# A change to a kernel

A Trainium2 kernel in Tile for eight cores. Each change is traced through the code before it is run; then its result is given, and at the end why.

## The inputs

From the reference program:

~~~python
D_MODEL = 1024
BATCH = 1
SEQ = 256
DEPTH = 2
HEAD_DIM = 64
BLOCK = 128
WINDOW = 128
A_Q_HEADS = 8
A_KV_HEADS = 2
A_GROUP = A_Q_HEADS // A_KV_HEADS
B_HEADS = 4
B_V_DIM = 2 * HEAD_DIM
D_FF = 2816
RMS_EPS = 1e-6
NEG_INF = -1e30
A_Q_COLS = A_Q_HEADS * HEAD_DIM
A_KV_COLS = A_KV_HEADS * HEAD_DIM
B_QK_COLS = B_HEADS * 2 * HEAD_DIM
B_V_COLS = B_HEADS * B_V_DIM
IN_COLS = A_Q_COLS + 2 * A_KV_COLS + 2 * B_QK_COLS + B_V_COLS
MIX_WIDTH = A_Q_COLS + B_V_COLS
SPLITS = list(np.cumsum([A_Q_COLS, A_KV_COLS, A_KV_COLS, B_QK_COLS, B_QK_COLS]))
kernel_name = "hybrid_swa_sink_diffattn_alibi_macaron"
_drawn_inputs = setup_float32
def setup_float32(seed: int = 0) -> dict:
    key = jax.random.key(0)
    ks = jax.random.split(key, 24)
    f32 = jnp.float32
    def nrm(k, shape, scale):
        return jax.random.normal(k, shape, f32) * scale
    def gain(k, shape):
        return 1.0 + 0.02 * jax.random.normal(k, shape, f32)
    return {
        "x": jax.random.normal(ks[0], (BATCH, SEQ, D_MODEL), f32),
        "ffn1_norm": gain(ks[1], (DEPTH, D_MODEL)),
        "ffn1_w_gate": nrm(ks[2], (DEPTH, D_MODEL, D_FF), D_MODEL ** -0.5),
        "ffn1_w_up": nrm(ks[3], (DEPTH, D_MODEL, D_FF), D_MODEL ** -0.5),
        "ffn1_w_down": nrm(ks[4], (DEPTH, D_FF, D_MODEL), D_FF ** -0.5),
        "mix_norm": gain(ks[5], (DEPTH, D_MODEL)),
        "w_in": nrm(ks[6], (DEPTH, D_MODEL, IN_COLS), D_MODEL ** -0.5),
        "sink": nrm(ks[7], (DEPTH, A_Q_HEADS), 0.5),
        "lam_q1": nrm(ks[8], (DEPTH, HEAD_DIM), 0.1),
        "lam_k1": nrm(ks[9], (DEPTH, HEAD_DIM), 0.1),
        "lam_q2": nrm(ks[10], (DEPTH, HEAD_DIM), 0.1),
        "lam_k2": nrm(ks[11], (DEPTH, HEAD_DIM), 0.1),
        "diff_subln": gain(ks[12], (DEPTH, B_V_DIM)),
        "w_out": nrm(ks[13], (DEPTH, MIX_WIDTH, D_MODEL), MIX_WIDTH ** -0.5),
        "ffn2_norm": gain(ks[14], (DEPTH, D_MODEL)),
        "ffn2_w_gate": nrm(ks[15], (DEPTH, D_MODEL, D_FF), D_MODEL ** -0.5),
        "ffn2_w_up": nrm(ks[16], (DEPTH, D_MODEL, D_FF), D_MODEL ** -0.5),
        "ffn2_w_down": nrm(ks[17], (DEPTH, D_FF, D_MODEL), D_FF ** -0.5),
        "final_norm": gain(ks[18], (D_MODEL,)),
    }
def setup_float32(seed=0):
    import zlib
    import numpy as np
    out = dict(_drawn_inputs(seed))
    spreads = {}
    factors = {'ffn1_norm': 4.012,
     'sink': 47.0,
     'lam_q1': 2.725,
     'diff_subln': 18.475,
     'ffn2_norm': 5.64,
     'final_norm': 8.422,
     'lam_k2': 4.095}
    for name, (base, spread) in spreads.items():
        noise = np.random.default_rng([zlib.crc32(name.encode()), seed]).standard_normal(out[name].shape)
        drawn = base * np.exp(spread * noise) if base else spread * noise
        out[name] = __import__('jax').numpy.asarray(drawn.astype(out[name].dtype))
    for name, factor in factors.items():
        out[name] = (out[name] * factor).astype(out[name].dtype)
    return out
def setup_inputs():
    return {k: jnp.asarray(v).astype(jnp.bfloat16) for k, v in setup_float32(0).items()}
~~~

## The kernel

This version passes the check below.

~~~python
from contextlib import ExitStack
import numpy as np
import ml_dtypes
import concourse.bass as bass
from concourse import mybir
GROUPS = [list(range(8))]
M8 = ("core_a", "core_b", "hbm")
BF, F32, I32 = mybir.dt.bfloat16, mybir.dt.float32, mybir.dt.int32
ACT = mybir.ActivationFunctionType
OP = mybir.AluOpType
AX = mybir.AxisListType
ENG = mybir.EngineType
EPS = 1e-6
LAM_INIT = [0.8 - 0.6 * float(np.exp(-0.3 * l)) for l in range(2)]
NK = (257, 256)
EV_OWN = {"ffn": 0, "mix": 1}
FW = (128, 128, 96)
def input_shard_spec():
    spec = {"x": (None, M8, None)}
    for n in ("ffn1", "ffn2"):
        spec[n + "_w_gate"] = (None, None, M8)
        spec[n + "_w_up"] = (None, None, M8)
        spec[n + "_w_down"] = (None, M8, None)
    return spec
def _tables():
    bf = ml_dtypes.bfloat16
    pos = np.array([r * 32 + h * 16 + t for h in range(2) for r in range(8) for t in range(16)])
    dist = np.abs(pos[:, None] - pos[None, :]).astype(np.float32)
    bias = np.zeros((8, 128, 4, 256), np.float32)
    for c in range(8):
        sa, sb = 2.0 ** (-(c + 1)), 2.0 ** (-2.0 * (c // 2 + 1))
        for h in range(2):
            d = dist[h * 128:(h + 1) * 128]
            bias[c, :, h] = np.where(d <= 128, -sa * d, -1e30)
            rows = d[(c % 2) * 64:(c % 2) * 64 + 64]
            bias[c, :, 2 + h] = -sb * np.concatenate([rows, rows])
    eye = np.eye(128, dtype=np.float32)
    sel = np.tile(np.eye(16, dtype=np.float32), (8, 1))
    pair = np.tile(np.eye(64, dtype=np.float32), (2, 1))
    cst = np.concatenate([eye, sel * 0.5, sel, pair], axis=1)
    return cst.astype(bf), bias.reshape(8, 128, 1024).astype(bf)
EARLY, LOAD = 900.0, 1000.0
WARM = (24, 0.5, 0.075)
class Plan:
    HOP = {"PE": 0.2}
    SELF = {"DVE": 0.12, "ACT": 0.15}
    def __init__(self):
        self.n = []
    def op(self, eng, cost, fn, deps=(), rank=0.0, lag=0.0, rel=0.0, warm=None):
        self.n.append((eng, cost, fn, [d for d in deps if d is not None], rank, lag, rel, warm))
        return len(self.n) - 1
    def schedule(self, busy):
        n = self.n
        users = [[] for _ in n]
        left = [len(x[3]) for x in n]
        for i, x in enumerate(n):
            for d in x[3]:
                users[d].append(i)
        ready = [x[6] for x in n]
        avail, free, order = {}, {}, []
        for i, x in enumerate(n):
            free.setdefault(x[0], 0.0)
            if left[i] == 0:
                avail.setdefault(x[0], []).append(i)
        while True:
            best = None
            for e, lst in avail.items():
                if lst:
                    t = max(free[e], min(ready[i] for i in lst))
                    if best is None or t < best[0]:
                        best = (t, e)
            if best is None:
                break
            t, e = best
            slack = 0.3 if e == "X" else 0.0
            i = min((i for i in avail[e] if ready[i] <= t + (slack if n[i][4] < LOAD else 0.0)), key=lambda i: (n[i][4], i))
            t = max(t, ready[i])
            if e == "X" and n[i][4] >= LOAD:
                hit = [b + (1.3 if wide else 0.7) for b, wide in busy
                       if b - n[i][1] - (0.3 if wide else 0.05) < t < b + (1.3 if wide else 0.7)]
                if hit:
                    for j in avail[e]:
                        if n[j][4] >= LOAD:
                            ready[j] = max(ready[j], max(hit))
                    continue
            avail[e].remove(i)
            gap = t - free[e]
            free[e] = t + n[i][1]
            order.append((t, i, gap))
            for u in users[i]:
                hop = self.HOP.get(e, 0.14) if n[u][0] != e else self.SELF.get(e, 0.0)
                ready[u] = max(ready[u], t + n[i][1] + n[i][5] + hop)
                left[u] -= 1
                if left[u] == 0:
                    avail.setdefault(n[u][0], []).append(u)
        assert len(order) == len(n)
        return order
    def run(self):
        n = self.n
        busy = []
        for _ in range(3):
            order = self.schedule(busy)
            busy = [(t, n[i][2].wide) for t, i, _ in order if n[i][0] == "X" and n[i][4] < EARLY and hasattr(n[i][2], "wide")]
        done = []
        for t, i, gap in sorted(order):
            eng, cost, fn, _, rank, _, _, warm = n[i]
            if eng == "X" and rank >= EARLY:
                gate = [d for d in done if d[0] <= t - 1.15]
                near = rank >= LOAD and any(t < b < t + 2.5 for b, _ in busy)
                fn(max(gate, key=lambda d: d[0])[1] if gate else None, 1.2 if near else 2.4)
            elif warm:
                fn(min(warm[0], int(max(0.0, gap - warm[1]) / warm[2])))
            else:
                ins = fn()
                if eng in ("DVE", "ACT") and ins is not None:
                    done.append((t + cost, ins))
def kernel(tc, ins, outs):
    nc = tc.nc
    out = outs[0]
    cst_np, bias_np = _tables()
    cst_d = nc.inline_tensor(cst_np, name="cst_tab")
    bias_d = nc.inline_tensor(bias_np, name="bias_tab")
    with ExitStack() as st:
        st.enter_context(tc.manual_schedule(engines={ENG.SP, ENG.PE, ENG.Activation, ENG.DVE}))
        wp = st.enter_context(tc.sbuf_pool(name="w", bufs=1))
        sb = st.enter_context(tc.sbuf_pool(name="sb", bufs=2))
        ps = st.enter_context(tc.psum_pool(name="ps", bufs=1))
        xo = wp.tile([16, 2, 1024], BF, name="xo")
        nc.scalar.preload_act_table_set("natural_log_exp_and_others")
        nc.sync.dma_start(out=xo[:], in_=ins["x"][0].rearrange("(h t) d -> t h d", h=2))
        cst = wp.tile([128, cst_np.shape[1]], BF, name="cst")
        nc.sync.dma_start(out=cst[:], in_=cst_d[:])
        gains_r = [wp.tile([16, 128], BF, name="gains_r0"), wp.tile([40, 128], BF, name="gains_r1")]
        nc.sync.dma_start(out=gains_r[0][:], in_=ins["ffn1_norm"].rearrange("l d -> (l d)").rearrange("(k p) -> k p", p=128))
        ident = cst[:, 0:128]
        sel = {0.5: cst[:, 128:144], 1.0: cst[:, 144:160]}
        pair = cst[:, 160:224]
        ones_d = wp.tile([128, 128], BF, name="ones_d")
        ones_v = wp.tile([128, 128], BF, name="ones_v")
        nc.vector.memset(ones_d[:], 1 / 1024.0)
        nc.vector.memset(ones_v[:], 1 / 128.0)
        ones_d, ones_v = ones_d[:], ones_v[:]
        subg_r = wp.tile([2, 128], BF, name="subg_r")
        warm_t = wp.tile([128, 128], BF, name="warm_t")
        nc.vector.memset(warm_t[:], 0.0)
        eps_t = wp.tile([128, 1], F32, name="eps_t")
        nc.vector.memset(eps_t[:], EPS)
        one32 = wp.tile([1, 1], F32, name="one32")
        nc.vector.memset(one32[:], 1.0)
        pads = []
        W = {}
        P = Plan()
        loaded = {}
        nload = [0]
        inflight = []
        def load(key, cost, dst, src):
            def f(gate, ahead=2.4):
                left, depth = 2.2 if early else ahead, 0
                while left > 0 and depth < min(6, len(inflight)):
                    depth += 1
                    left -= inflight[-depth][1]
                i = nc.sync.dma_start(out=dst, in_=src)
                for g in (None if early else gate, inflight[-depth][0] if left <= 0 or depth == 6 else None):
                    if g is not None:
                        tc.add_manual_dep(i.ins, g.ins.name,
                                          mybir.DependencyInfo(mybir.DependencyClass.Sync, mybir.DependencyReason.DATA),
                                          reason="pace the loads")
                inflight.append((i, cost))
            early = key[:2] == (0, "ffn1") or key[:2] == (0, "mix") and key[2] != "out"
            if len(inflight) < 5:
                f(None)
                loaded[key] = pre
            else:
                nload[0] += 1
                loaded[key] = P.op("X", cost, f, [pre], (EARLY if early else LOAD) + nload[0], lag=0.9)
        pre = P.op("X", 4.55, lambda: None, lag=0.9)
        def queue_ffn(l, nm):
            wg = wp.tile([128, 8, 352], BF, name=f"wg{l}{nm}")
            wu = wp.tile([128, 8, 352], BF, name=f"wu{l}{nm}")
            wd = wp.tile([128, 3, 1024], BF, name=f"wd{l}{nm}")
            for src, dst in ((nm + "_w_gate", wg), (nm + "_w_up", wu)):
                for k0 in range(0, 8, 2):
                    load((l, nm, src[-2:]), 0.55, dst[:, k0:k0 + 2, :],
                         ins[src][l, k0 * 128:(k0 + 2) * 128, :].rearrange("(k p) f -> p k f", p=128))
            for f, fw in enumerate(FW):
                load((l, nm, "wn"), 0.75, wd[0:fw, f, :], ins[nm + "_w_down"][l, f * 128:f * 128 + fw, :])
            W[l, nm] = (wg, wu, wd)
        def queue_mix(l):
            wi = wp.tile([128, 8, 576], BF, name=f"wi{l}")
            src = ins["w_in"][l].rearrange("(k p) c -> p k c", p=128)
            for dst0, n, off in ((0, 64, spid * 64), (64, 64, 512 + (spid // 4) * 64),
                                 (128, 128, 768 + (spid // 2) * 128), (256, 128, 1280 + (spid // 2) * 128),
                                 (384, 64, 640 + (spid // 4) * 64), (448, 128, 1792 + (spid // 2) * 128)):
                kn = 512 // n // (1 + l)
                for k0 in range(0, 8, kn):
                    load((l, "mix", "in" if dst0 < 384 else "iv"), 0.73 / (1 + l), wi[:, k0:k0 + kn, dst0:dst0 + n], src[:, k0:k0 + kn, bass.ds(off, n)])
            if l == 0:
                load("bias", 0.8, bias[:], bias_d[bass.ds(spid, 1), :, :].rearrange("o p (a b) -> p (o a) b", a=4))
            wo = wp.tile([128, 2, 1024], BF, name=f"wo{l}")
            pads.append(wo[64:128, 0, :])
            load((l, "mix", "out"), 0.4, wo[0:64, 0, :], ins["w_out"][l, bass.ds(spid * 64, 64), :])
            load((l, "mix", "out"), 0.8, wo[:, 1, :], ins["w_out"][l, bass.ds(512 + (spid // 2) * 128, 128), :])
            W[l, "mix"] = (wi, wo)
        queue_ffn(0, "ffn1")
        spid = nc.sync.partition_id()
        bias = wp.tile([128, 4, 256], BF, name="bias")
        sink_b = wp.tile([128, 2], BF, name="sink_b")
        lam_r = wp.tile([1, 4, 2, 64], BF, name="lam_r")
        smalls = []
        def small(dst, src):
            smalls.append((dst, src))
        for r0, n, src in ((0, 16, "mix_norm"), (16, 16, "ffn2_norm"), (32, 8, "final_norm")):
            v = ins[src] if n == 8 else ins[src].rearrange("l d -> (l d)")
            nc.gpsimd.dma_start(out=gains_r[1][r0:r0 + n, :], in_=v.rearrange("(k p) -> k p", p=128))
        nc.gpsimd.dma_start(out=subg_r[:], in_=ins["diff_subln"][:, :])
        for i, n in enumerate(("lam_q1", "lam_q2", "lam_k1", "lam_k2")):
            small(lam_r[:, i, :, :], ins[n][:, :].unsqueeze(0))
        queue_mix(0)
        queue_ffn(0, "ffn2")
        queue_ffn(1, "ffn1")
        queue_mix(1)
        queue_ffn(1, "ffn2")
        gains = wp.tile([128, 56], F32, name="gains")
        G_AT = [0, 16, 32, 8, 24, 40, 48]
        subg = wp.tile([128, 2], F32, name="subg")
        q_a, q_bd, o_a, o_b = [], [], [], []
        k_a = wp.tile([128, 2, 128], BF, name="k_a")
        k_b = wp.tile([128, 2, 128], BF, name="k_b")
        pads.append(k_a[:])
        for h in range(2):
            for lst, nm in ((q_a, "q_a"), (q_bd, "q_bd"), (o_a, "o_a"), (o_b, "o_b")):
                t = wp.tile([128, 128], BF, name=f"{nm}{h}")
                pads.append(t[:])
                lst.append(t)
        vpid = nc.vector.partition_id()
        mm = nc.tensor.matmul
        def psb(h, tag, nm, shape):
            return ps.tile(shape, F32, name=nm, tag=f"{tag}{h}")
        def warmers(ap, n, start=True):
            for _ in range(n):
                mm(ap, lhsT=warm_t[:], rhs=warm_t[:], start=start, stop=True, skip_group_check=True)
        def rows_to_cols(part):
            n = (16, 40, 2)[part]
            rows = (*gains_r, subg_r)[part]
            S = {}
            def f():
                S["p"] = psb(1, "x0" if part else "x2", f"gp{part}", [128, 512])
                mm(S["p"][:, 0:n], lhsT=rows[:], rhs=ident[0:n, 0:n], start=True, stop=True)
            def g():
                if part < 2:
                    nc.vector.tensor_copy(gains[:, 16 * part:16 * part + n], S["p"][:, 0:n])
                else:
                    for l in range(2):
                        nc.vector.tensor_scalar(subg[:, l:l + 1], S["p"][:, l:l + 1], 1.0 - LAM_INIT[l], None, OP.mult)
            return f, g
        def transpose_rows(part, rank, **kw):
            f, g = rows_to_cols(part)
            return P.op("DVE", 0.2, g, [P.op("PE", 0.1, f, rank=rank, **kw)], rank)
        wt = []
        def warm0(n):
            def f():
                if not wt:
                    wt.append(psb(1, "x0", "warm0", [128, 128]))
                warmers(wt[0][:], n)
            return f
        P.op("PE", 2.3, warm0(13), rank=-2)
        gains0 = transpose_rows(0, -1, rel=2.3)
        cvec = [wp.tile([128, 1], F32, name=f"cv{l}") for l in range(2)]
        lam_p = wp.tile([1, 2, 2, 64], F32, name="lam_p")
        lam_s = wp.tile([1, 2, 2], F32, name="lam_s")
        lam_d = wp.tile([1, 2], F32, name="lam_d")
        ones_r = wp.tile([1, 128], F32, name="ones_r")
        lam_ps = []
        def lam_mul():
            nc.vector.memset(ones_r[:], 1.0)
            for cv in cvec:
                nc.vector.memset(cv[0:64, :], 1.0)
            return nc.vector.tensor_tensor(lam_p[:], lam_r[:, 0:2], lam_r[:, 2:4], OP.mult)
        def lam_sum():
            return nc.vector.tensor_reduce(lam_s[:], lam_p[:], AX.X, OP.add)
        def lam_exp():
            return nc.scalar.activation(lam_s[:], lam_s[:], ACT.Exp)
        def lam_dif():
            return nc.vector.tensor_tensor(lam_d[:], lam_s[:, 1], lam_s[:, 0], OP.subtract)
        def lam_col(tile):
            lam_ps.append(tile[:, 258:260])
            mm(lam_ps[0], lhsT=ones_r[:], rhs=lam_d[:], start=True, stop=True, skip_group_check=True)
        def lam_cv():
            for l in range(2):
                i = nc.vector.tensor_scalar(cvec[l][64:128, :], lam_ps[0][64:128, l:l + 1], -LAM_INIT[l], None, OP.add)
            return i
        def rsqrt(out_ap, v, parts=128):
            nc.scalar.activation(out_ap, v, ACT.Ln, bias=eps_t[0:parts])
            return nc.scalar.activation(out_ap, out_ap, ACT.Exp, scale=-0.5)
        xres = [None, None]
        sent = []
        step = [0, 0]
        gos = {}
        def exchange(h, dst, src, pat, rank, deps, kind="s", cost=0.73):
            stream = f"{kind}{h}{step[h] % 2}"
            def f():
                st2 = ExitStack()
                if sent:
                    st2.enter_context(tc.issue_after(sent[-1].ins))
                with st2, tc.collective(replica_groups=GROUPS, shared_outs=[dst()[:]], sems=1, stream=stream) as cc:
                    (r,) = cc.sems
                    inc = cc.remote_dma_broadcast_einops(dst()[:], src(), remote_sem=r, **pat)
                    cc.wait_inc(r, inc, acquire=[dst()[:]])
                    sent.append(cc.last_trigger)
            f.wide = kind != "r" and step[h] in ((2, 5) if kind == "c" else (3, 6))
            go = P.op("POOL", 0.05, lambda: None, deps, rank, lag=0.2)
            gos[kind, h] = go
            return P.op("X", cost, f, [go], rank, lag=0.15)
        def owner(h, T, prev, selm, kdim, rank, last=False, after=()):
            i = step[h]
            step[h] += 1
            S = {}
            get_rc = T["rc"]
            def res_mm():
                S["w"] = psb(h, "x0", f"wt{h}_{i}", [128, 128])[:]
                S["own"] = psb(h, "own", f"own{h}_{i}", [128, 512])
                for n, r in enumerate(xres[h]):
                    mm(S["own"][:, 0:128], lhsT=ident, rhs=r[:], start=(n == 0), stop=False, skip_group_check=True)
            def own_mm(n=0):
                if i == 0:
                    S["own"] = psb(h, "own", f"own{h}_{i}", [128, 512])
                own = S["own"]
                warmers(S.get("w"), n)
                rc = get_rc()
                for k in range(8):
                    mm(own[:, k * 16:(k + 1) * 16], lhsT=rc[0:kdim, k * 128:(k + 1) * 128], rhs=selm,
                       start=(i == 0), stop=True, skip_group_check=True)
            def xg():
                S["xg"] = sb.tile([128, 8, 16], BF, name=f"xg{h}_{i}", tag=f"xg{h}")
                if not last:
                    T["ev"] = sb.tile([128, 8, 128], BF, name=f"ev{h}_{i}", tag=f"ev{h}")
                return nc.vector.tensor_tensor(S["xg"][:], S["own"][:, 0:128].rearrange("p (k t) -> p k t", k=8),
                                               gains[:, G_AT[i]:G_AT[i] + 8].unsqueeze(2).to_broadcast([128, 8, 16]), OP.mult)
            def square():
                S["sq"] = sb.tile([128, 128], BF, name=f"sq{h}_{i}", tag=f"sq{h}")
                return nc.scalar.activation(S["sq"][:], S["own"][:, 0:128], ACT.Square)
            def hi():
                S["hi"] = sb.tile([128, 128], BF, name=f"hi{h}_{i}", tag=f"hi{h}")
                return nc.scalar.copy(S["hi"][:], S["own"][:, 0:128])
            def lo():
                xres[h] = [S["hi"]]
                if i:
                    xres[h].append(sb.tile([128, 128], BF, name=f"lo{h}_{i}", tag=f"lo{h}"))
                    return nc.vector.tensor_tensor(xres[h][1][:], S["own"][:, 0:128], S["hi"][:], OP.subtract)
            def ssq(n=0):
                warmers(S.get("w"), n)
                for k in range(8):
                    sqk = S["sq"][:, k * 16:(k + 1) * 16]
                    if last:
                        mm(S["own"][0:16, 128:129], lhsT=sqk, rhs=ones_d[:, 0:1], start=(k == 0), stop=(k == 7), skip_group_check=True)
                    else:
                        mm(S["own"][:, 128:144], lhsT=ones_d, rhs=sqk, start=(k == 0), stop=(k == 7), skip_group_check=True)
            if i:
                n_res = P.op("PE", 0.13, res_mm, [T["evac"], T["res"]], rank)
                n_own = P.op("PE", 0.2, own_mm, [prev, n_res], rank, warm=(24, 0.15, 0.07))
            else:
                n_own = P.op("PE", 0.2, own_mm, [], rank, rel=2.3)
            n_xg = P.op("DVE", 0.2, xg, [n_own, gains0 if i in (0, 3) else gains1[0]], rank)
            n_sq = P.op("ACT", 0.17, square, [n_own, n_xg], rank)
            n_ssq = P.op("PE", 0.2, ssq, [n_sq], rank, warm=(8, 0.05, 0.07) if i else None)
            if (h, i) == (1, 0):
                P.op("PE", 0.45, warm0(4), [n_own], 0.5)
                P.op("PE", 0.6, warm0(10), [n_ssq], 1.5)
            if last:
                def trans():
                    S["fin"] = sb.tile([16, 1024], BF, name=f"fin{h}", tag=f"fin{h}", bufs=1)
                    S["f"] = [psb(h, "x0", f"f0{h}", [128, 512]), psb(h, "x1", f"f1{h}", [128, 512])]
                    for k in range(8):
                        mm(S["f"][k // 4][0:16, (k % 4) * 128:(k % 4 + 1) * 128], lhsT=S["xg"][:, k, :], rhs=ident,
                           start=True, stop=True, skip_group_check=True)
                def rs():
                    S["rs"] = sb.tile([16, 1], F32, name=f"rs{h}_{i}", tag=f"rsl{h}")
                    return rsqrt(S["rs"][:], S["own"][0:16, 128:129], 16)
                def ev0():
                    nc.scalar.activation(S["fin"][:, 0:512], S["f"][0][0:16, :], ACT.Copy, scale=S["rs"][:])
                def ev1():
                    nc.vector.tensor_scalar(S["fin"][:, 512:1024], S["f"][1][0:16, :], S["rs"][:], None, OP.mult)
                n_tr = P.op("PE", 0.5, trans, [n_xg, n_ssq], rank)
                n_rs = P.op("ACT", 0.4, rs, [n_ssq], rank)
                n_e0 = P.op("ACT", 0.57, ev0, [n_rs, n_tr], rank)
                n_e1 = P.op("DVE", 0.66, ev1, [n_rs, n_tr], rank)
                T["all"] = wp.tile([16, 8, 1024], BF, name=f"all{h}")
                n_x = exchange(h, lambda: T["all"], lambda: S["fin"][:], {"repeat": "R p f -> S p R f"}, rank, [n_e0, n_e1])
                def store():
                    nc.sync.dma_start(out=out[0].rearrange("(r h t) d -> h t r d", r=8, h=2)[h], in_=T["all"][:])
                return P.op("SP", 0.4, store, [n_x], rank)
            def rs():
                S["rs"] = sb.tile([128, 16], F32, name=f"rs{h}_{i}", tag=f"rs{h}")
                T["RS"] = sb.tile([128, 8, 16], F32, name=f"RS{h}_{i}", tag=f"RS{h}")
                return rsqrt(S["rs"][:], S["own"][:, 128:144])
            n_rs = P.op("ACT", 0.42, rs, [n_ssq], rank)
            n_hi = P.op("ACT", 0.17, hi, [n_own, n_rs], rank)
            n_lo = P.op("DVE", 0.2, lo, [n_hi], rank + 2.4)
            T["res"] = n_lo
            n_x = exchange(h, lambda: T["ev"], lambda: S["xg"][:].rearrange("p k t -> p (k t)"),
                           {"repeat": "R p f -> S p R f"}, rank, [n_xg, *after])
            T["n_rs"] = exchange(h, lambda: T["RS"], lambda: S["rs"][:], {"repeat": "R p f -> S p R f"}, rank, [n_rs], "r", 0.2)
            return n_x
        def rs_column(h, T, tile, deps, rank):
            def f():
                mm(tile()[:, 256:257], lhsT=T["RS"][0:1].rearrange("p a b -> p (a b)"), rhs=one32[0:1, 0:1], start=True, stop=True, skip_group_check=True)
            def g():
                T["rsc"] = sb.tile([128, 1], F32, name=f"rsc{h}_{step[h]}_{rank}", tag=f"rsc{h}")
                return nc.vector.tensor_copy(T["rsc"][:], tile()[:, 256:257])
            return P.op("DVE", 0.07, g, [P.op("PE", 0.15, f, deps + [T["n_rs"]], rank)], rank)
        def scatter(h, T, y0, y1, rank, kind, scaled=None):
            i = step[h]
            S = {}
            def ys():
                if "ys" not in S:
                    S["ys"] = sb.tile([128, 1024], BF, name=f"ys{h}_{i}", tag=f"ys{h}")
                    T["rcv"] = sb.tile([128, 1024], BF, name=f"rc{h}_{i}", tag=f"rc{h}")
                return S["ys"]
            def e0():
                if scaled:
                    return nc.vector.tensor_scalar(ys()[:, 0:512], T["y"][0][:], T["rsc"][:], None, OP.mult)
                return nc.vector.tensor_copy(ys()[:, 0:512], T["y"][0][:])
            def e1():
                return nc.scalar.activation(ys()[:, 512:1024], T["y"][1][:], ACT.Copy, scale=T["rsc"][:] if scaled else 1.0)
            n0 = P.op("DVE", 0.64, e0, [y0] + ([scaled] if scaled else []), rank)
            n1 = P.op("ACT", 0.52, e1, [y1] + ([scaled] if scaled else []), rank)
            T["evac"] = n1 if EV_OWN[kind] else n0
            T["rc"] = lambda: T["rcv"]
            return exchange(h, lambda: T["rcv"], lambda: S["ys"][:], {"rearrange": "R (S t) f -> S (R t) f"}, rank, [n0, n1], "c")
        def xk(T, k):
            return T["ev"][:, :, k * 16:(k + 1) * 16]
        def ffn(h, l, nm, T, prev, rank):
            wg, wu, wd = W[l, nm]
            S = {}
            bank = {("g", 0): "x0", ("g", 1): "x1", ("g", 2): "x2", ("u", 0): "own", ("u", 1): "x0", ("u", 2): "x1"}
            def gu(which, w, f, part):
                def fn(n=0):
                    if part == 0:
                        S[which, f] = psb(h, bank[which, f], f"{which}{f}{h}{l}{nm}", [128, 512])
                        warmers(S[which, f][:, 256:384], n)
                    fw = FW[f]
                    for k in range(part * 4, part * 4 + 4):
                        mm(S[which, f][0:fw, 0:128], lhsT=w[:, k, f * 128:f * 128 + fw], rhs=xk(T, k), start=(k == 0), stop=(k == 7))
                return fn
            def sig(f, stage):
                def fn():
                    fw = FW[f]
                    if stage == 0:
                        S["e", f] = sb.tile([128, 128], F32, name=f"e{h}{l}{nm}{f}", tag=f"e{h}{f}", bufs=1)
                        S["a", f] = sb.tile([128, 128], F32, name=f"a{h}{l}{nm}{f}", tag=f"a{h}{f}", bufs=1)
                        S["h", f] = sb.tile([128, 128], BF, name=f"h{h}{l}{nm}{f}", tag=f"h{h}{f}")
                    e, a = S["e", f][0:fw], S["a", f][0:fw]
                    if stage == 0:
                        return nc.vector.tensor_tensor(a, S["g", f][0:fw, 0:128], T["RS"][0:fw].rearrange("p a b -> p (a b)"), OP.mult)
                    if stage == 1:
                        return nc.scalar.activation(e, a, ACT.Exp, scale=-1.0)
                    if stage == 2:
                        return nc.vector.tensor_scalar(e, e, 1e18, None, OP.min)
                    if stage == 3:
                        return nc.scalar.activation(e, e, ACT.Ln, bias=1.0)
                    if stage == 4:
                        return nc.scalar.activation(e, e, ACT.Exp, scale=-1.0)
                    if stage == 5:
                        return nc.vector.tensor_tensor(a, a, e, OP.mult)
                    return nc.vector.tensor_tensor(S["h", f][0:fw], S["u", f][0:fw, 0:128], a, OP.mult)
                return fn
            def down(n, f):
                def fn():
                    if f == 0:
                        T.setdefault("y", [None, None])[n] = psb(h, ("own", "x2")[n], f"y{n}{h}{l}{nm}", [128, 512])
                    fw = FW[f]
                    mm(T["y"][n][:], lhsT=S["h", f][0:fw], rhs=wd[0:fw, f, n * 512:(n + 1) * 512], start=(f == 0), stop=(f == 2))
                return fn
            act, hm, gs = [], [], []
            ws = [loaded[l, nm, x] for x in ("te", "up", "wn")]
            for f in range(3):
                extra = []
                for part in range(2):
                    first = f == 0 and part == 0
                    prev = P.op("PE", 0.265, gu("g", wg, f, part), [prev, ws[0]] + extra, rank, warm=((4, 0.3, 0.1) if (l, nm, h) == (0, "ffn1", 0) else (24, 0.1, 0.07) if (nm, h) == ("ffn2", 0) else WARM) if first else None)
                t = P.op("DVE", 0.2, sig(f, 0), [prev, T["n_rs"]], rank)
                gs.append(t)
                for stage, (e, c) in enumerate((("ACT", 0.2), ("DVE", 0.14), ("ACT", 0.2), ("ACT", 0.2), ("DVE", 0.2))):
                    t = P.op(e, c, sig(f, stage + 1), [t], rank)
                act.append(t)
            for f in range(3):
                for part in range(2):
                    prev = P.op("PE", 0.265, gu("u", wu, f, part), [prev, ws[1]] + ([gs[f - 1]] if f else [T["res"]]), rank)
                hm.append(P.op("DVE", 0.2, sig(f, 6), [prev, act[f]], rank))
                if f == 0:
                    rsc = rs_column(h, T, lambda: S["u", 0], [prev], rank)
            d = {}
            for n, f in ((0, 0), (0, 1), (1, 0), (1, 1), (0, 2), (1, 2)):
                prev = d[n, f] = P.op("PE", 0.263, down(n, f), [hm[f], prev, hm[0], rsc, gs[2], ws[2]], rank)
            return d[0, 2], d[1, 2], rsc
        vs = [[None, None], [None, None]]
        def proj(h, l, T, prev, rank):
            wi, _ = W[l, "mix"]
            S = {}
            def pack(c, cp):
                def fn():
                    if "xt" not in S:
                        S["xt"] = sb.tile([128, 8, 128], BF, name=f"xt{h}{l}", tag=f"xt{h}", bufs=1)
                    s = slice(c * 4, c * 4 + 4)
                    cp(S["xt"][:, s, :].rearrange("p k (r t) -> p k r t", r=8),
                       T["ev"][:].rearrange("p r (k t) -> p k r t", k=8)[:, s])
                return fn
            def qkm(j, part):
                def fn(n=0):
                    if part == 0:
                        S["qk", j] = psb(h, f"x{j}", f"qk{j}{h}{l}", [128, 512])
                        warmers(S["qk", j][:, 256:384], n)
                    for k in range(part * 4, part * 4 + 4):
                        mm(S["qk", j][:, 0:128], lhsT=wi[:, k, j * 128:(j + 1) * 128], rhs=xk(T, k), start=(k == 0), stop=(k == 7))
                return fn
            def vm(part):
                def fn():
                    if part == 0:
                        S["vp"] = psb(h, "x0", f"vp{h}{l}", [128, 512])
                    for k in range(part * 4, part * 4 + 4):
                        mm(S["vp"][:, 0:192], lhsT=S["xt"][:, k, :], rhs=wi[:, k, 384:576], start=(k == 0), stop=(k == 7))
                return fn
            def RS():
                return T["RS"][:].rearrange("p a b -> p (a b)")
            def ev_qa():
                return nc.vector.scalar_tensor_tensor(q_a[h][0:64, :], S["qk", 0][0:64, 0:128], 0.125, RS()[0:64], OP.mult, OP.mult)
            def ev_ka():
                return nc.vector.tensor_tensor(k_a[0:64, h, :], S["qk", 0][64:128, 0:128], RS()[64:128], OP.mult)
            def ev_qb():
                for c in range(2):
                    r, t = slice(c * 64, (c + 1) * 64), bass.ds((vpid % 2) * 64, 64)
                    i = nc.vector.scalar_tensor_tensor(q_bd[h][r, r], S["qk", 1][r, t], 0.125, RS()[r, t], OP.mult, OP.mult)
                return i
            def ev_kb():
                return nc.vector.tensor_tensor(k_b[:, h, :], S["qk", 2][:, 0:128], RS(), OP.mult)
            def ev_v():
                vs[l][h] = sb.tile([128, 192], BF, name=f"v{h}{l}", tag=f"v{h}")
                return nc.scalar.mul(vs[l][h][:], S["vp"][:, 0:192], T["rsc"][:])
            e, c, cp = ("ACT", 0.6, nc.scalar.copy) if h else ("DVE", 0.2, nc.vector.tensor_copy)
            p0 = P.op(e, c, pack(0, cp), [prev], rank)
            p1 = P.op(e, c, pack(1, cp), [prev], rank)
            wn = loaded[l, "mix", "in"]
            res = []
            for j in range(3):
                for part in range(2):
                    prev = P.op("PE", 0.265, qkm(j, part), [prev, wn], rank, warm=WARM if (j, part) == (0, 0) else None)
                if j == 1 and (h, l) == (0, 0):
                    t = P.op("PE", 0.13, lambda: lam_col(S["qk", 1]), [prev, lam_done], rank + 1)
                    setup.append(P.op("DVE", 0.14, lam_cv, [t], rank + 1))
                if j == 1:
                    rsc = rs_column(h, T, lambda: S["qk", 1], [prev], rank)
                if j == 0:
                    res += [P.op("DVE", 0.2, ev_qa, [prev, T["n_rs"]], rank), P.op("DVE", 0.2, ev_ka, [prev, T["n_rs"]], rank)]
                elif j == 1:
                    res += [P.op("DVE", 0.3, ev_qb, [prev, T["n_rs"]], rank)]
                else:
                    res += [P.op("DVE", 0.2, ev_kb, [prev, T["n_rs"]], rank)]
            vrank = rank + 3.2 - h
            for part in range(2):
                prev = P.op("PE", 0.4, vm(part), [prev, p0, p1, res[0], res[1], rsc, loaded[l, "mix", "iv"]], vrank)
            vrank = rank + 2.5 - h
            return res, P.op("ACT", 0.3, ev_v, [prev, rsc], vrank)
        def attn(h, l, T, prevs, vv, rank):
            _, wo = W[l, "mix"]
            S = {}
            def score(m):
                def fn():
                    if m == 0:
                        S["sm"] = sb.tile([128, 4, 2], F32, name=f"sm{h}{l}", tag=f"sm{h}")
                        S["da"] = sb.tile([128, 128], BF, name=f"da{h}{l}", tag=f"da{h}")
                        S["db"] = sb.tile([128, 64], BF, name=f"db{h}{l}", tag=f"db{h}")
                    S["s", m] = s = psb(h, f"x{m + 1}", f"s{m}{h}{l}", [128, 512])
                    S["e", m] = sb.tile([128, 257], BF, name=f"e{m}{h}{l}", tag=f"pe{m}{h}", bufs=1)
                    q, k = ((q_a, k_a), (q_bd, k_b))[m]
                    mm(s[:, 0:256], lhsT=q[h][:], rhs=k[:].rearrange("p a b -> p (a b)"), start=True, stop=False, skip_group_check=True)
                    mm(s[:, 0:256], lhsT=ident, rhs=bias[:, 2 * m + h, :], start=False, stop=True, skip_group_check=True)
                    if m == 0:
                        mm(s[:, 256:257], lhsT=ident, rhs=sink_b[:, l:l + 1], start=True, stop=True, skip_group_check=True)
                return fn
            def top(m):
                def fn():
                    return nc.vector.tensor_reduce(S["sm"][:, 0, m:m + 1], S["s", m][:, 0:NK[m]], AX.X, OP.max, negate=True)
                return fn
            def expo(m):
                def fn():
                    return nc.scalar.activation(S["e", m][:, 0:NK[m]], S["s", m][:, 0:NK[m]], ACT.Exp, bias=S["sm"][:, 0, m:m + 1],
                                         accum_out=S["sm"][:, 1, m:m + 1])
                return fn
            def diag(m):
                def fn():
                    sm = S["sm"]
                    nc.vector.reciprocal(sm[:, 2, m:m + 1], sm[:, 1, m:m + 1])
                    if m == 0:
                        nc.vector.tensor_scalar(S["da"][:], ident, sm[:, 2, 0:1], None, OP.mult)
                    else:
                        nc.vector.tensor_scalar(S["db"][:], pair, sm[:, 2, 1:2], cvec[l][:], OP.mult, OP.mult)
                return fn
            def pt(b):
                def fn(n=0):
                    S["pt", b] = p = psb(h, ("x0", "own")[b], f"pt{b}{h}{l}", [128, 512])
                    warmers(p[:, 256:384], n)
                    S["pts", b] = sb.tile([128, 192], BF, name=f"pts{b}{h}{l}", tag=f"pts{b}{h}", bufs=1)
                    c = slice(b * 128, (b + 1) * 128)
                    mm(p[:, 0:128], lhsT=S["e", 0][:, c], rhs=S["da"][:], start=True, stop=True, skip_group_check=True)
                    mm(p[:, 128:192], lhsT=S["e", 1][:, c], rhs=S["db"][:], start=True, stop=True, skip_group_check=True)
                return fn
            def ev_pt(b):
                def fn():
                    return (nc.scalar.copy if b == 0 else nc.vector.tensor_copy)(S["pts", b][:], S["pt", b][:, 0:192])
                return fn
            def pv(m):
                def fn():
                    S["o", m] = o = psb(h, f"x{m + 1}", f"o{m}{h}{l}", [128, 512])
                    c, r = ((slice(0, 128), slice(0, 128)), (slice(64, 192), slice(128, 192)))[m]
                    for b in range(2):
                        mm(o[:, 0:r.stop - r.start], lhsT=vs[l][b][:, c], rhs=S["pts", b][:, r], start=(b == 0), stop=(b == 1))
                return fn
            def osq():
                S["osq"] = sb.tile([128, 64], BF, name=f"osq{h}{l}", tag=f"osq{h}")
                return nc.scalar.activation(S["osq"][:], S["o", 1][:, 0:64], ACT.Square)
            def ev_oa():
                return nc.vector.tensor_copy(o_a[h][0:64, :], S["o", 0][0:64, 0:128])
            def oss():
                S["os"] = psb(h, "x0", f"os{h}{l}", [128, 64])
                mm(S["os"][:], lhsT=ones_v, rhs=S["osq"][:], start=True, stop=True)
            def ors():
                S["ors"] = sb.tile([128, 64], F32, name=f"ors{h}{l}", tag=f"ors{h}")
                return rsqrt(S["ors"][:], S["os"][:])
            def ev_ob():
                return nc.vector.scalar_tensor_tensor(o_b[h][:, bass.ds((vpid % 2) * 64, 64)], S["o", 1][:, 0:64], subg[:, l:l + 1], S["ors"][:], OP.mult, OP.mult)
            def outp(m, n):
                def fn():
                    if m == 0:
                        T.setdefault("y", [None, None])[n] = psb(h, ("x1", "own")[n], f"ym{n}{h}{l}", [128, 512])
                    mm(T["y"][n][:], lhsT=(o_a, o_b)[m][h][:], rhs=wo[:, m, n * 512:(n + 1) * 512], start=(m == 0), stop=(m == 1))
                return fn
            ex, dg = [], []
            for m in range(2):
                first = [None] * 3
                s = P.op("PE", 0.25, score(m), prevs[m] + prevs[2 + m] + [loaded["bias"]], rank)
                tops = t = P.op("DVE", 0.34, top(m), [s, first[0]], rank)
                ex.append(P.op("ACT", 0.45, expo(m), [t, first[1]], rank))
            for m in range(2):
                dg.append(P.op("DVE", 0.35, diag(m), [ex[m], first[2]] + setup, rank))
            T["soft"] = (tops, ex[1], dg[1])
            pe = []
            for b in range(2):
                p = P.op("PE", 0.12, pt(b), dg + [vv[h]], rank, warm=(12, 0.2, 0.07))
                pe.append(P.op("ACT" if b == 0 else "DVE", 0.24, ev_pt(b), [p], rank))
            n_ob = P.op("PE", 0.08, pv(1), pe + vv, rank)
            n_oa = P.op("PE", 0.12, pv(0), pe + [n_ob], rank)
            n_sq = P.op("ACT", 0.12, osq, [n_ob], rank)
            n_ea = P.op("DVE", 0.2, ev_oa, [n_oa], rank)
            n_ss = P.op("PE", 0.06, oss, [n_sq], rank)
            n_rs = P.op("ACT", 0.5, ors, [n_ss], rank)
            n_eb = P.op("DVE", 0.2, ev_ob, [n_rs], rank)
            pr = [P.op("PE", 0.263, outp(0, n), [n_ea, loaded[l, "mix", "out"]], rank) for n in range(2)]
            y0 = P.op("PE", 0.263, outp(1, 0), [n_eb, pr[0]], rank)
            y1 = P.op("PE", 0.263, outp(1, 1), [n_eb, pr[1], y0], rank)
            return y0, y1
        TS = [{}, {}]
        cur = []
        for h in range(2):
            TS[h]["rc"] = (lambda h: lambda: xo[:, h, :])(h)
            cur.append(owner(h, TS[h], None, ident[0:16, 0:16], 16, h))
        def small_loads():
            with tc.issue_after(sent[-1].ins):
                for dst, src in smalls:
                    nc.gpsimd.dma_start(out=dst, in_=src)
                gpid = nc.gpsimd.partition_id()
                for l in range(2):
                    nc.gpsimd.dma_start(out=sink_b[:, l:l + 1], in_=ins["sink"][l, bass.ds(gpid, 1)].partition_broadcast(128))
        def zero(ap):
            return lambda: nc.vector.memset(ap, 0.0)
        for p in pads:
            P.op("DVE", 0.2, zero(p), [cur[1], TS[1]["n_rs"]], 3.5)
        n_small = P.op("POOL", 4.5, small_loads, [TS[0]["n_rs"], TS[1]["n_rs"]], 3.0)
        gains1 = [transpose_rows(1, 6.5, deps=[gains0], rel=11.0)]
        setup = [transpose_rows(2, 6.6, deps=gains1, rel=11.0)]
        rank = 4
        for l in range(2):
            for nm in ("ffn1", "mix", "ffn2"):
                last = l == 1 and nm == "ffn2"
                if nm == "mix":
                    if l == 0:
                        t = n_small
                        for e, c, f in (("DVE", 0.5, lam_mul), ("DVE", 0.34, lam_sum), ("ACT", 0.1, lam_exp), ("DVE", 0.07, lam_dif)):
                            t = P.op(e, c, f, [t], 9.5, rel=13.0)
                        lam_done = t
                    pr, vv = [], []
                    for h in range(2):
                        a, b = proj(h, l, TS[h], cur[h], rank + h)
                        pr += [a[0:2], a[2:4]]
                        vv.append(b)
                xs = []
                for h in range(2):
                    r = rank + 2 + h
                    if nm == "mix":
                        y0, y1 = attn(h, l, TS[h], pr, vv, r)
                        xs.append(scatter(h, TS[h], y0, y1, r, "mix"))
                for h in range(2):
                    r = rank + 2 + h
                    after = []
                    if nm == "mix":
                        x = xs[h]
                        after = [gos["c", 1]]
                    else:
                        y0, y1, rsc = ffn(h, l, nm, TS[h], cur[h], r)
                        x = scatter(h, TS[h], y0, y1, r, "ffn", rsc)
                    cur[h] = owner(h, TS[h], x, sel[1.0 if nm == "mix" else 0.5], 128, r + 2 if last and h == 0 else r, last, after)
                rank += 4
        P.run()
~~~

## The check

Each version is built for the chip and then run in the instruction-level simulator with its race detector on. The run must end, and the outputs must be finite and agree with the reference within bounds. A version can fail by a data race, a semaphore race, a deadlock, NaN or inf, wrong values, a read of memory that it has not written, or a refusal by the build. The simulator fills memory that was never written with NaN and refuses most reads of bytes that still belong to an earlier tile. Tile gives a tile its slot at its first write; tiles of one tag take their slots in the order in which the code first writes them, while other ready work may be reordered; a deadlock over slots is found when the kernel is built.

## Change 1, to the kernel above

~~~diff
--- before.py
+++ after.py
@@ -295,6 +295,8 @@
         xres = [None, None]
         sent = []
         step = [0, 0]
+        def xk(T, k):
+            return T["ev"][:, :, k * 16:(k + 1) * 16]
         gos = {}
         def exchange(h, dst, src, pat, rank, deps, kind="s", cost=0.73):
             stream = f"{kind}{h}{step[h] % 2}"
@@ -332,8 +334,7 @@
                        start=(i == 0), stop=True, skip_group_check=True)
             def xg():
                 S["xg"] = sb.tile([128, 8, 16], BF, name=f"xg{h}_{i}", tag=f"xg{h}")
-                if not last:
-                    T["ev"] = sb.tile([128, 8, 128], BF, name=f"ev{h}_{i}", tag=f"ev{h}")
+                T["ev"] = sb.tile([128, 8, 128], BF, name=f"ev{h}_{i}", tag=f"ev{h}")
                 return nc.vector.tensor_tensor(S["xg"][:], S["own"][:, 0:128].rearrange("p (k t) -> p k t", k=8),
                                                gains[:, G_AT[i]:G_AT[i] + 8].unsqueeze(2).to_broadcast([128, 8, 16]), OP.mult)
             def square():
@@ -367,28 +368,40 @@
                 P.op("PE", 0.45, warm0(4), [n_own], 0.5)
                 P.op("PE", 0.6, warm0(10), [n_ssq], 1.5)
             if last:
-                def trans():
-                    S["fin"] = sb.tile([16, 1024], BF, name=f"fin{h}", tag=f"fin{h}", bufs=1)
-                    S["f"] = [psb(h, "x0", f"f0{h}", [128, 512]), psb(h, "x1", f"f1{h}", [128, 512])]
-                    for k in range(8):
-                        mm(S["f"][k // 4][0:16, (k % 4) * 128:(k % 4 + 1) * 128], lhsT=S["xg"][:, k, :], rhs=ident,
-                           start=True, stop=True, skip_group_check=True)
                 def rs():
                     S["rs"] = sb.tile([16, 1], F32, name=f"rs{h}_{i}", tag=f"rsl{h}")
+                    T["RS"] = sb.tile([128, 1], F32, name=f"RS{h}_{i}", tag=f"RSl{h}")
                     return rsqrt(S["rs"][:], S["own"][0:16, 128:129], 16)
+                n_rs = P.op("ACT", 0.4, rs, [n_ssq], rank)
+                n_x = exchange(h, lambda: T["ev"], lambda: S["xg"][:].rearrange("p k t -> p (k t)"),
+                               {"repeat": "R p f -> S p R f"}, rank, [n_xg, *after])
+                n_rs = exchange(h, lambda: T["RS"], lambda: S["rs"][:], {"repeat": "R t f -> S (R t) f"}, rank, [n_rs], "r", 0.2)
+                def trans(c):
+                    def f(n=0):
+                        if c == 0:
+                            S["fin"] = sb.tile([128, 1024], BF, name=f"fin{h}", tag=f"fin{h}", bufs=1)
+                            S["f"] = [psb(h, "x1", f"f0{h}", [128, 512]), psb(h, "x2", f"f1{h}", [128, 512])]
+                            warmers(S["f"][0][:, 0:128], n)
+                        for k in range(4):
+                            mm(S["f"][c][:, k * 128:(k + 1) * 128], lhsT=xk(T, c * 4 + k), rhs=ident,
+                               start=True, stop=True, skip_group_check=True)
+                    return f
                 def ev0():
-                    nc.scalar.activation(S["fin"][:, 0:512], S["f"][0][0:16, :], ACT.Copy, scale=S["rs"][:])
+                    return nc.vector.tensor_scalar(S["fin"][:, 0:512], S["f"][0][:], T["RS"][:], None, OP.mult)
                 def ev1():
-                    nc.vector.tensor_scalar(S["fin"][:, 512:1024], S["f"][1][0:16, :], S["rs"][:], None, OP.mult)
-                n_tr = P.op("PE", 0.5, trans, [n_xg, n_ssq], rank)
-                n_rs = P.op("ACT", 0.4, rs, [n_ssq], rank)
-                n_e0 = P.op("ACT", 0.57, ev0, [n_rs, n_tr], rank)
-                n_e1 = P.op("DVE", 0.66, ev1, [n_rs, n_tr], rank)
-                T["all"] = wp.tile([16, 8, 1024], BF, name=f"all{h}")
-                n_x = exchange(h, lambda: T["all"], lambda: S["fin"][:], {"repeat": "R p f -> S p R f"}, rank, [n_e0, n_e1])
-                def store():
-                    nc.sync.dma_start(out=out[0].rearrange("(r h t) d -> h t r d", r=8, h=2)[h], in_=T["all"][:])
-                return P.op("SP", 0.4, store, [n_x], rank)
+                    return nc.scalar.activation(S["fin"][:, 512:1024], S["f"][1][:], ACT.Copy, scale=T["RS"][:])
+                def store(c):
+                    def f():
+                        (nc.sync, nc.scalar)[c].dma_start(
+                            out=out[0].rearrange("(r h t) d -> h r t d", r=8, h=2)[h][:, :, c * 512:(c + 1) * 512],
+                            in_=S["fin"][:, c * 512:(c + 1) * 512])
+                    return f
+                t0 = P.op("PE", 0.25, trans(0), [n_x], rank, warm=(20, 0.2, 0.075))
+                t1 = P.op("PE", 0.25, trans(1), [t0], rank)
+                e0 = P.op("DVE", 0.66, ev0, [n_rs, t0], rank)
+                e1 = P.op("ACT", 0.57, ev1, [n_rs, t1], rank)
+                P.op("SP", 0.4, store(0), [e0], rank)
+                return P.op("ACT", 0.1, store(1), [e1], rank)
             def rs():
                 S["rs"] = sb.tile([128, 16], F32, name=f"rs{h}_{i}", tag=f"rs{h}")
                 T["RS"] = sb.tile([128, 8, 16], F32, name=f"RS{h}_{i}", tag=f"RS{h}")
@@ -427,8 +440,6 @@
             T["evac"] = n1 if EV_OWN[kind] else n0
             T["rc"] = lambda: T["rcv"]
             return exchange(h, lambda: T["rcv"], lambda: S["ys"][:], {"rearrange": "R (S t) f -> S (R t) f"}, rank, [n0, n1], "c")
-        def xk(T, k):
-            return T["ev"][:, :, k * 16:(k + 1) * 16]
         def ffn(h, l, nm, T, prev, rank):
             wg, wu, wd = W[l, nm]
             S = {}
~~~

### Trace

1. The diff, hunk by hunk.
 - `xk` moves above `exchange`; same body, indexing `T["ev"]`.
 - `xg` makes an `ev{h}` tile at every step, `last` included (`sb`, two slots).
 - `last` branch: `rs` also makes `RS{h}_6`, [128,1] F32, tag `RSl{h}`.
 - Two exchanges replace the one on `all{h}`: `ev` on stream `s{h}1`, `RS` on `r{h}1`.
 - `trans(c)`: `fin` becomes [128,1024]; PSUM tags become `x1`, `x2`; `lhsT=xk(...)`; warmers are added.
 - `ev0` moves to DVE, `ev1` to ACT; both scale by `T["RS"]`.
 - The store becomes two DMAs, on `nc.sync` and `nc.scalar`, straight from `fin`.
 - The old `xk` is removed.

2. Scope of `xk`. It is a function in `kernel`, defined before `owner`, and `ffn` and `proj` find it by closure. It reads `T` only when called. This closes.

3. Who writes `T["ev"]` at i = 6, and is the slot free? `owner` runs for i = 0..6, so `ev{h}` tiles are made seven times over two slots, and i = 6 takes the slot of i = 4. The readers of ev 4 are `pack` and `qkm` of layer 1's `proj`. A peer sends its xg 6 only after `own_mm` has summed rc rows from all cores. Each core's rows come from `down` in ffn2, which reads ev 5, and ev 5 itself needed the mix result built from ev 4. So every core has consumed ev 4 before any peer can send ev 6. The exchange also declares `shared_outs=[dst()[:]]`. `dst` is called after `xg` has run, because the POOL op depends on `n_xg`. No early overwrite is found.

4. Streams. `step[h]` is 7 when the last exchanges are created, so they are `s{h}1` and `r{h}1`. The `r` stream was last at parity 1 for i = 4 (`step` = 5). The old code also used `s{h}1` here. Each exchange has its own `cc.sems` and one `wait_inc`, as at steps 0 to 5, and all cores emit one identical plan. Could the new r wait meet an older increment? The i = 4 r transfer had to be acquired before its `rs_column` and hence before scatter 5, which precedes i = 6. Closed.

5. The RS pattern. The source is `S["rs"]`, [16,1]; `"R t f -> S (R t) f"` puts core R's 16 values at partitions 16R to 16R+15. For R = 0 that is 0..15, for R = 3 it is 48..63, for R = 7 it is 112..127. All 128 partitions are written. Each transfer carries 16 runs of 4 bytes. The scatter already lands blocks at `(R t)` partitions, and the old final exchange already sent a 16-partition source. The Python name `n_rs` is rebound, but the list `[n_rs]` is built with the ACT op first, so there is no self-dependency.

6. Token order. xg is [128, 8 k, 16 t], flattened to (k t); ev is [128, 8 R, 128]. `xk(T, 0)` is ev[:, :, 0:16], shape [128, 8, 16], whose columns run over (R, t): column 0 is core 0 token 0, column 17 is core 1 token 1, column 127 is core 7 token 15. With the identity as rhs, out[16R+t, d] = xg of that token at chunk k. c = 0 takes k = 0..3, c = 1 takes 4..7, each at columns k·128 of one 512-column bank. RS at partition 16R+t is that token's factor. Rows and scales agree.

7. Is the strided stationary operand legal? xk has two free dims: 8 steps of 128 elements and 16 of 1, 128 columns in all. The passing `gu` used this pattern only as the moving operand, and `proj` packs it into `xt` before using it as `lhsT`, which raises a doubt. The Trainium skill, on SBUF, describes an operand as one start address with step and count pairs in a 4-D layout, partitions from dim 0 alone. Both later dims stay inside a partition and the count is 128, the array's width. `xt` also serves as a fast contiguous weight. No printed line refuses the operand; the builder's own check is not printed.

8. PSUM. For half h the last writer of `x1` is `u2`, read by `sig(2, 6)`; of `x2` it is `y1`, read by scatter's `e1` on ACT. Both reads precede the c exchange on which own_mm of i = 6 depends. `wt` sits on `x0`, `own` on its own tag, so f0 and f1 collide with neither. Up to 20 warmers write f0's first 128 columns with `start=True`; k = 0 then overwrites them with `start=True`. Later starts clear bits only, and nothing accumulates here. `e0` waits on t0, and t1 writes the other bank. Each bank is fully written, 512 columns on 128 partitions, before it is read.

9. Evictions. DVE takes one PSUM tensor and a [128,1] fp32 SBUF scalar; ACT Copy takes an SBUF scale. Both write bf16 to SBUF. The reads of `T["RS"]` follow the r exchange through `n_rs`. The two halves of `fin` are disjoint, and each half is single-use (`bufs=1`, one tile per h). SBUF falls by two 16 KiB `all` tiles; `fin` keeps 2 KiB per partition.

10. The stores. DRAM side: `(r h t) d -> h r t d`, at [h] and 512 columns, gives [8,16,512]; the SBUF side is [128,512]. Both hold 65,536 elements, in the order (r, t, d). For h = 1, r = 7, t = 15 the row is 7·32+16+15 = 255, the last. Would differing ranks be refused? The other plain DMAs printed match shape for shape, so this is new. The skill's DMA page describes each side's access pattern with its own slowest dim, and takes k dividing both: 8 and 128 give k = 8. SBUF partitions are stepped by dim 0 only, as it requires. c = 0 and c = 1 touch disjoint columns, and the two h disjoint rows. Issuing from ACT is HWDGE, which is permitted. The ACT DMA reads what ACT just wrote; Tile's tracking supplies that wait.

11. Plan details. `trans(0)` takes `n` because it has `warm`; `trans(1)` is called with none and defaults to 0. `store` returns None, so `done` is not polluted. The removed `n_tr` dependency on `n_ssq` guarded nothing now used, since x0 is no longer reused by f.

12. Weighing. No ordering, slot or value fault is certain. The riskiest new access is the remote write of ev 6 into the slot of ev 4, closed by the dependence of every peer's send on all cores' scatter of step 6. The remaining risk is the build: the two-dimensional `lhsT` and the DMA with [8,16,512] against [128,512]. Neither is refused by a printed line. The forecast is a pass, with a refusal by the build as the main alternative.

Verdict before the run: it passes the check (chance of passing: 73 in 100).

### Result

The version was refused by the build.

~~~text
AssertionError: matmul: the stationary operand (lhsT) lowers to [[1024, 128], [128, 8], [1, 16]], which must be a [K, M] pattern with exactly one free dimension (got 3 dims including the partition dim); slice or rearrange lhsT so its free dims merge (the compiler back end: "RHS AP can only have one free dimension")
~~~

## Trying a fix

The message gives the pattern of `lhsT=xk(T, c * 4 + k)` in the new `trans`: 128 partitions at step 1024, then 8 blocks at step 128 and 16 tokens at step 1. `ev` is [128, 8, 128] and the slice keeps 16 of each core's 128 elements, so the two free dims cannot merge. Without a DoubleRow `perf_mode`, as here, a stationary operand may have only one. Step 7 raised this doubt and wrongly dismissed it. The other `xk` uses, in `gu` and `qkm`, are `rhs`; the other printed `lhsT` operands have one free dim or merge to one. The repair can supply 128 contiguous tokens per chunk, in order (R, t). `proj` already does so by packing `ev` into `xt`; the same copy, in the idle `xt{h}` slot, keeps the exchange and the direct stores of the change.

~~~diff
--- before.py
+++ after.py
@@ -377,4 +377,12 @@
                                {"repeat": "R p f -> S p R f"}, rank, [n_xg, *after])
                 n_rs = exchange(h, lambda: T["RS"], lambda: S["rs"][:], {"repeat": "R t f -> S (R t) f"}, rank, [n_rs], "r", 0.2)
+                def pack(c):
+                    def f():
+                        if "xt" not in S:
+                            S["xt"] = sb.tile([128, 8, 128], BF, name=f"xt{h}{i}", tag=f"xt{h}", bufs=1)
+                        s = slice(c * 4, c * 4 + 4)
+                        return nc.vector.tensor_copy(S["xt"][:, s, :].rearrange("p k (r t) -> p k r t", r=8),
+                                                     T["ev"][:].rearrange("p r (k t) -> p k r t", k=8)[:, s])
+                    return f
                 def trans(c):
                     def f(n=0):
@@ -384,5 +392,5 @@
                             warmers(S["f"][0][:, 0:128], n)
                         for k in range(4):
-                            mm(S["f"][c][:, k * 128:(k + 1) * 128], lhsT=xk(T, c * 4 + k), rhs=ident,
+                            mm(S["f"][c][:, k * 128:(k + 1) * 128], lhsT=S["xt"][:, c * 4 + k, :], rhs=ident,
                                start=True, stop=True, skip_group_check=True)
                     return f
@@ -397,6 +405,8 @@
                             in_=S["fin"][:, c * 512:(c + 1) * 512])
                     return f
-                t0 = P.op("PE", 0.25, trans(0), [n_x], rank, warm=(20, 0.2, 0.075))
-                t1 = P.op("PE", 0.25, trans(1), [t0], rank)
+                p0 = P.op("DVE", 0.2, pack(0), [n_x], rank)
+                p1 = P.op("DVE", 0.2, pack(1), [n_x], rank)
+                t0 = P.op("PE", 0.25, trans(0), [p0], rank, warm=(20, 0.2, 0.075))
+                t1 = P.op("PE", 0.25, trans(1), [t0, p1], rank)
                 e0 = P.op("DVE", 0.66, ev0, [n_rs, t0], rank)
                 e1 = P.op("ACT", 0.57, ev1, [n_rs, t1], rank)
~~~

Each `lhsT` becomes `xt[:, k, :]`, 128 partitions by 128 contiguous elements. The copy view is the one `proj` passes with, and token order stays (R, t). The tile reuses tag `xt{h}`, whose last readers are layer 1's `vm` matmuls, so no space is added and no slot cycle arises. The main remaining risk was hidden behind this refusal: the stores pair a DRAM shape [8, 16, 512] with an SBUF shape [128, 512], and the new [16, 1] exchange is untried. Chance of passing: 74 in 100.

The patched version passed the check.

The run confirms that the packed `lhsT` is accepted and that values, order and slots pass the check, the stores and the [16, 1] exchange included; the patched version was not run on a chip. The patch cures the fault for the check. It gives up feeding `ev` straight to `trans`: each half now waits for a DVE copy. Those copies could sit on ACT instead, as `proj` does for h = 1.

## Why change 1 failed

The deciding rule comes from the message, and holds for a matmul without a DoubleRow `perf_mode`, as here: the stationary operand must be a [K, M] pattern with exactly one free dimension. Before the change the rule was kept because `xk` was only ever the moving operand. The old `trans` took `S["xg"][:, k, :]`, 16 contiguous elements, and `vm` took its chunk from the packed `xt`.

On a chip. The build refuses this version, so no program exists and nothing reaches a chip.

The trace in hindsight. Step 7 reached the right operand and the right doubt, then closed it wrongly: "Both later dims stay inside a partition and the count is 128, the array's width." It took the general 4-D layout of an SBUF operand as enough for a stationary operand. The code gave the counter-evidence, which the step itself cited: `proj` spends two copies on `xt` only for `vm`, while `qkm` streams `xk(T, k)` unpacked. Step 7 explained that copy away with "`xt` also serves as a fast contiguous weight"; by the message's rule, `vm` needs it for the build to accept its `lhsT`, whatever it does for speed. Every printed `lhsT` in the passing kernel has one free dimension once its dims are merged. The closing "No printed line refuses the operand" rests on the absence of a rule. Step 12 still named the two-dimensional `lhsT` as a build risk, but ranked it below a pass.

Step 12's other build doubt, the store of [8,16,512] from [128,512], is unchanged in the patched version, so it was no fault. Step 2's reading, that `xk` reads `T` only when called, holds.

To carry over. When a slice that served as a matmul's moving operand becomes `lhsT`, write out its step and count pairs and check that the free dimensions merge into one; a copy made before another `lhsT` of the same data is a sign that they do not.
